# A change to a kernel

A Trainium2 kernel in Tile. Each change is traced through the code before it is run; then its result is given, and at the end why.

## The inputs

From the reference program:

~~~python
D_MODEL = 1024
BATCH = 1
SEQ = 512
DEPTH = 4
N_MIXERS = 4
N_CONV_LAYERS = (DEPTH + 3) // 4
N_HGRN_LAYERS = (DEPTH + 2) // 4
N_MLSTM_LAYERS = (DEPTH + 1) // 4
N_SB_LAYERS = DEPTH // 4
D_FF = 2816
FFN_CONV = 3
CONV_WIDTH = 31
HGRN_EXPAND = 128
HGRN_HEADS = D_MODEL // HGRN_EXPAND
HGRN_FDIM = HGRN_HEADS * HGRN_EXPAND
HGRN_VDIM = D_MODEL // HGRN_HEADS
HGRN_CHUNK = 32
MLSTM_INNER = 2 * D_MODEL
MLSTM_HEADS = 4
MLSTM_HDIM = MLSTM_INNER // MLSTM_HEADS
MLSTM_CONV = 4
MLSTM_QKV_BLOCK = 4
MLSTM_CHUNK = 64
SB_HEADS = 16
SB_HDIM = D_MODEL // SB_HEADS
SB_BLOCK = 128
DN_ALPHA = (2.0 * DEPTH) ** 0.25
DN_BETA = (8.0 * DEPTH) ** -0.25
LN_EPS = 1e-5
RMS_EPS = 1e-6
kernel_name = 'hybrid_interleaved_conditioned_trunk'
~~~

The reference program's inputs, by name, type and shape:

~~~text
x: float32 [1, 512, 1024]
c: float32 [1, 1024]
ada_w: float32 [4, 1024, 6144]
ada_b: float32 [4, 6144]
post_ln_g: float32 [4, 2, 1024]
post_ln_b: float32 [4, 2, 1024]
ffn_w_up: float32 [4, 1024, 5632]
ffn_conv_w: float32 [4, 3, 5632]
ffn_conv_b: float32 [4, 5632]
ffn_w_down: float32 [4, 2816, 1024]
cc_w_pw1: float32 [1, 1024, 2048]
cc_b_pw1: float32 [1, 2048]
cc_dw_w: float32 [1, 31, 1024]
cc_dw_b: float32 [1, 1024]
cc_ln_g: float32 [1, 1024]
cc_ln_b: float32 [1, 1024]
cc_w_pw2: float32 [1, 1024, 1024]
cc_b_pw2: float32 [1, 1024]
hg_lb_logits: float32 [4, 1024]
hg_w_in: float32 [1, 1024, 4096]
hg_norm_g: float32 [1, 128]
hg_w_out: float32 [1, 1024, 1024]
ml_w_up: float32 [1, 1024, 4096]
ml_conv_w: float32 [1, 4, 2048]
ml_conv_b: float32 [1, 2048]
ml_w_q: float32 [1, 512, 4, 4]
ml_w_k: float32 [1, 512, 4, 4]
ml_w_v: float32 [1, 512, 4, 4]
ml_w_gates: float32 [1, 6144, 8]
ml_b_gates: float32 [1, 8]
ml_norm_g: float32 [1, 2048]
ml_skip: float32 [1, 2048]
ml_w_down: float32 [1, 2048, 1024]
sb_w_qkv: float32 [1, 1024, 3072]
sb_w_out: float32 [1, 1024, 1024]
~~~

## The kernel

This version passes the check below. Parts that the changes do not touch are left out, as marked.

~~~python
import math
from contextlib import ExitStack, contextmanager
import numpy as np
import concourse.bass as bass
import concourse.tile as tile
from concourse import mybir
from concourse._compat import with_exitstack
F32 = mybir.dt.float32
F32R = mybir.dt.float32r
AF = mybir.ActivationFunctionType
ALU = mybir.AluOpType
PSUM = bass.MemoryType.PSUM
P = 128
D = 1024
T = 512
KD = D // P
NT = T // P
DEPTH = 4
D_FF = 2816
NF = D_FF // P
ALPHA = (2.0 * DEPTH) ** 0.25
LN_EPS = 1e-5
RMS_EPS = 1e-6
I32 = mybir.dt.int32
CONV_W = 31
CONV_G = 7
CONV_PE = 4 * CONV_G
HC = 32
QKS = 6
STEPS = dict(q0=-1.69, k0=-0.87, z0=-0.6, z1=-0.39, s0=-0.19, w0=0.2, s1=0.3, w1=0.5, m0=1.13)
# ... lines 31 to 40 stand in the diff
CB = 4
FB = 4
WBUFS = 3
TAIL = 3
HEAD = 3
C_CONVW, C_CONVB, C_ADAB, C_PG, C_PB, C_MIX = 0, 132, 176, 224, 240, 256
def pack_up(w):
    k, n = w.shape
    return w.reshape(k // P, P, n // P, P).transpose(2, 1, 0, 3).reshape(n // P, P, (k // P) * P)
def pack_down(w):
    k, n = w.shape
    a = w.reshape(k // (2 * P), 2, P, n // T, T)
    return a.transpose(3, 0, 2, 1, 4).reshape((n // T) * (k // (2 * P)), P, 2 * T)
def cols(v):
    return v.reshape(-1, P).T
def pack(inp):
    a = {k: np.asarray(v) for k, v in inp.items()}
    o = {}
    o["x"] = a["x"].reshape(T, D)
    o["c"] = a["c"].reshape(1, D)
    o["ident"] = np.eye(P, dtype=np.float32)
    for i in range(DEPTH):
        o[f"ada{i}"] = a["ada_w"][i].T.reshape(48, P, D)
        mix = []
# ... lines 65 to 67 left out
        elif i == 1:
            mix = [cols(a["hg_lb_logits"].reshape(-1))]
        elif i == 2:
            mix = [cols(a["ml_conv_w"][0].reshape(-1)), cols(a["ml_conv_b"][0]), cols(a["ml_norm_g"][0]),
                   cols(a["ml_skip"][0])]
        par = np.concatenate(
            [cols(a["ffn_conv_w"][i].reshape(-1)), cols(a["ffn_conv_b"][i]), cols(a["ada_b"][i]),
             cols(a["post_ln_g"][i].reshape(-1)), cols(a["post_ln_b"][i].reshape(-1))] + mix, axis=1)
# ... lines 76 to 83 left out
    dw = np.zeros((CONV_PE, D), np.float32)
# ... lines 85 to 88 left out
    o["hqf"] = pack_up(w[:, :2 * D])
    o["hv"] = pack_down(w[:, 2 * D:3 * D])
    o["hg"] = pack_up(w[:, 3 * D:])
# ... lines 92 to 113 left out
    o["sqk"] = pack_up(w[:, :2 * D])
    o["sv"] = pack_down(w[:, 2 * D:])
# ... lines 116 to 120 left out
class Trunk:
    def __init__(self, ctx, tc, ins, out):
        self.ctx, self.tc, self.nc, self.ins, self.out = ctx, tc, tc.nc, ins, out
        nc = self.nc
        E = ctx.enter_context
        self.const = E(tc.tile_pool(name="const", bufs=1))
        self.wp = E(tc.tile_pool(name="wp", bufs=2))
        self.xp = E(tc.tile_pool(name="xp", bufs=1))
        self.sp = E(tc.tile_pool(name="sp", bufs=2))
        self.ps = E(tc.tile_pool(name="ps", bufs=1, space=PSUM))
# ... lines 131 to 139 left out
        self.sbc = self.const.tile([P, D], F32, name="sbc")
        cb = self.wp.tile([P, D], F32, tag="raw", bufs=3, name="cb")
        nc.sync.dma_start(out=cb, in_=ins["c"].broadcast_to([P, D]))
        nc.scalar.activation(out=self.sbc, in_=cb, func=AF.Silu)
        self.X = [self.xp.tile([P, D], F32, name=f"X{t}") for t in range(NT)]
        self.par = {}
# ... lines 146 to 152 left out
        self.late = 0
# ... lines 154 to 158 left out
    def begin_layer(self, i):
        nc = self.nc
        w = self.ins[f"par{i}"].shape[1]
        par = self.sp.tile([P, 368], F32, tag="par", name=f"par{i}")
        nc.sync.dma_start(out=par[:, :w], in_=self.ins[f"par{i}"])
        self.par[i] = par
        ab = self.sp.tile([P, 48], F32, tag="adab", name=f"adab{i}")
        nc.vector.tensor_copy(ab, par[:, C_ADAB:C_ADAB + 48])
        nc.vector.tensor_scalar(out=ab[:, 8:24], in0=ab[:, 8:24], scalar1=1.0, scalar2=None, op0=ALU.add)
        nc.vector.tensor_scalar(out=ab[:, 32:48], in0=ab[:, 32:48], scalar1=1.0, scalar2=None, op0=ALU.add)
# ... lines 169 to 174 left out
        for j in js:
            self.ada_q.append((i, j, ab, ac))
    def ada_unit(self, pool, bufs):
        nc = self.nc
        i, j, ab, ac = self.ada_q.pop(0)
        raw = pool.tile([P, D], F32, tag="araw", bufs=bufs, name=f"ada{i}_{j}")
        nc.sync.dma_start(out=raw, in_=self.ins[f"ada{i}"][j])
        nc.vector.tensor_tensor_reduce(out=raw, in0=raw, in1=self.sbc, scale=1.0, scalar=ab[:, j:j + 1],
                                       op0=ALU.mult, op1=ALU.add, accum_out=ac[:, j:j + 1])
    def fill(self, n=1):
        for _ in range(n):
            if self.apool is not None and self.ada_q:
# ... lines 187 to 189 left out
    def behind(self):
        with ExitStack() as es:
            for z in self.chain or ():
                es.enter_context(self.tc.issue_after(z.ins))
# ... lines 194 to 198 left out
    def unit(self, w, u, name, gate=None, rowc=None, pool=None, bufs=WBUFS, prio=WPRIO, into=None):
        nc = self.nc
        pool = pool or self.wp
        with self.tc.high_priority(offset=prio):
            raw = self.wp.tile([P, D], F32, tag="raw", bufs=3, name=f"r_{name}_{u}")
            nc.sync.dma_start(out=raw, in_=w[u])
            if gate is not None:
                r = raw.rearrange("p (a c) -> p a c", a=2)
                gr = gate.rearrange("p (a c) -> p a c", a=1).broadcast_to([P, 2, T])
                if rowc is None:
                    nc.vector.tensor_tensor(out=r, in0=r, in1=gr, op=ALU.mult)
                else:
                    nc.vector.scalar_tensor_tensor(out=r, in0=r, scalar=rowc, in1=gr, op0=ALU.mult, op1=ALU.mult)
            return self.parts(raw, f"{name}_{u}", pool, bufs, into)
    def parts(self, raw, name, pool=None, bufs=WBUFS, into=None):
        nc = self.nc
        pool = pool or self.wp
        tile_ = into or (lambda tag, nm: pool.tile([P, D], F32R, tag=tag, bufs=bufs, name=nm))
        hi = tile_("whi", f"wh_{name}")
# ... lines 218 to 221 left out
    def bank(self, name, tag="mm"):
        b = self.turn[tag].pop(0)
        self.turn[tag].append(b)
        return self.ps.tile([P, T], F32, tag=f"bank{b}", name=name)
    @contextmanager
    def together(self, *ready):
        traced = self.nc.cur_bb.bb.instructions
        n = len(traced)
        with self.tc.manual_schedule(engines={mybir.EngineType.PE}), self.tc.high_priority(offset=GPRIO):
# ... lines 231 to 237 left out
    def up_mm(self, ps, hl, c0, c1, ks=range(KD)):
# ... lines 239 to 244 left out
    def up_head(self, w, us, name):
        hl = {}
        for u in us:
            hl[u] = self.unit(w, u, name)
            self.pre[u] = self.bank(f"p_{name}_{u}")
# ... lines 250 to 252 left out
        self.late = 3
    def up(self, w, u, name, fills=1):
        if u in self.pre:
            ps = self.pre.pop(u)
        else:
            if self.late:
                self.late -= 1
                with self.behind():
                    hl = self.unit(w, u, name)
            else:
                hl = self.unit(w, u, name)
            ps = self.bank(f"p_{name}_{u}")
# ... lines 265 to 267 left out
    def ring(self, pool, src, name, keep=False, slots=None):
        nc = self.nc
        memo = {}
        def act(k, h):
            key = k if keep else (k, h)
            if key not in memo:
                with self.tc.high_priority(offset=WPRIO):
                    if slots:
                        ah, al = slots(k)
                    else:
                        ah = pool.tile([P, T], F32R, tag="ah", bufs=8, name=f"{name}h{k}_{h}")
                        al = pool.tile([P, T], F32R, tag="al", bufs=8, name=f"{name}l{k}_{h}")
# ... lines 280 to 284 left out
    def down(self, w, nk, act, name, halves, evict, head=0, tail=0, gate=None, rowc=None, early=0, turn=None, spare=None):
        npair = nk // 2
        def load(h, kp, into=None):
            return self.unit(w, h * npair + kp, name, None if gate is None else gate[:, h * T:(h + 1) * T], rowc, into=into)
        def mm(bank, h, t, kp, hl, first, last):
            for a in range(2):
# ... lines 291 to 293 left out
                for n, (l, r) in enumerate(((ah, wh), (al, wh), (ah, wl))):
                    self.nc.tensor.matmul(bank, l[:, ts_], r, start=(kp == first and a == n == 0),
                                          stop=(kp == last and a == 1 and n == 2))
        if early:
            hls = [load(0, kp) for kp in range(early)]
            for t0 in (0, 2):
                banks = [self.bank(f"pe_{name}_{t0 + t}") for t in range(2)]
                for kp in range(early):
                    for t in range(2):
                        mm(banks[t], 0, t0 + t, kp, hls[kp], 0, early - 1)
                for t in range(2):
                    evict(0, t0 + t, banks[t], True)
            self.psum(**turn)
        for h in range(halves):
            banks = [self.bank(f"p_{name}_{h}_{t}") for t in range(NT)]
            k0 = early if h == 0 else 0
            nh = head if h == 0 else 0
            nt = tail if h == halves - 1 else 0
            end = npair - 1
            hls = [load(h, kp) for kp in range(k0, nh)]
            for t0 in (0, 2):
                for kp in range(k0, nh):
                    for t in (t0, t0 + 1):
                        mm(banks[t], h, t, kp, hls[kp], k0, end)
            for kp in range(max(nh, k0), npair - nt):
                hl = load(h, kp)
                for t in range(NT):
                    mm(banks[t], h, t, kp, hl, k0, end)
            hls = [load(h, kp, spare if kp > npair - nt else None) for kp in range(npair - nt, npair)]
            for t in range(NT):
# ... lines 324 to 335 stand in the diff
                ts_ = slice(t * P, (t + 1) * P)
                wh, wl = (z[:, a * T:(a + 1) * T] for z in hl)
                for n, (l, r) in enumerate(((ah, wh), (al, wh), (ah, wl))):
                    self.nc.tensor.matmul(bank, l[:, ts_], r, start=(kp == first and a == n == 0),
                                          stop=(kp == last and a == 1 and n == 2))
        for h, kps in early:
            hls = [load(h, kp) for kp in kps]
            for t0 in (0, 2):
                banks = [self.bank(f"pe_{name}_{h}_{t0 + t}") for t in range(2)]
                for kp, hl in zip(kps, hls):
                    for t in range(2):
                        mm(banks[t], h, t0 + t, kp, hl, kps[0], kps[-1])
                    if kp == kps[-1]:
                        for t in range(2):
                            evict(h, t0 + t, banks[t], True)
                    yield
        banks = [self.bank(f"p_{name}_0_{t}") for t in range(NT)]
        for kp in bridge:
            hl = load(0, kp)
# ... lines 355 to 361 stand in the diff
                for kp, hl in zip(left[h], hls[h]):
                    mm(bank, h, t, kp, hl, left[h][0] if h else bridge[0], left[h][-1])
                evict(h, t, bank)
    def gate_rows(self, ep, i, which, tag="tr"):
        nc = self.nc
        gc = self.adac[i][:, (16 if which == 0 else 40):]
        gb = ep.tile([P, D], F32, name=f"gate{i}_{which}")
        if not (which == 1 and i):
            for q in range(2):
                dg = self.sp.tile([P, T], F32, tag="u", bufs=4, name=f"dg{i}_{which}_{q}")
                for j in range(4):
                    nc.vector.tensor_scalar(out=dg[:, j * P:(j + 1) * P], in0=self.ident,
                                            scalar1=gc[:, 4 * q + j:4 * q + j + 1], scalar2=None, op0=ALU.mult)
                ps = self.bank(f"gb{i}_{which}_{q}", tag)
                nc.tensor.matmul(ps, self.onesr.bitcast(F32), dg, start=True, stop=True)
                nc.scalar.copy(gb[:, q * T:(q + 1) * T], ps)
            return gb
        name = f"dg{i}_{which}"
        raw = self.wp.tile([P, D], F32, tag="raw", bufs=3, name=f"r_{name}")
# ... lines 381 to 384 left out
        for q in range(2):
            ps = self.bank(f"gb{i}_{which}_{q}", tag)
# ... lines 387 to 390 left out
    def post_rows(self, i, which, tile):
        nc = self.nc
        rows = []
        for n in ("png", "pnb"):
            r = tile(f"{n}{i}_{which}")
            nc.sync.dma_start(out=r, in_=self.ins[f"{n}{i}"][which:which + 1, :].broadcast_to([P, D]))
            rows.append(r)
        return rows
    def settle(self):
        nc = self.nc
        if self.due is None:
            return
        g, b = self.post_rows(*self.due, lambda n: self.wp.tile([P, D], F32, tag="raw", bufs=3, name=n))
        self.due = None
        for t in range(NT):
            nc.vector.tensor_tensor(out=self.X[t], in0=self.X[t], in1=g, op=ALU.mult)
            nc.vector.tensor_tensor(out=self.X[t], in0=self.X[t], in1=b, op=ALU.add)
    def mod_cols(self, i, which, prev):
# ... lines 409 to 411 left out
        sc = ac[:, (8 if which == 0 else 32):][:, :KD]
        if prev is None:
            return sc, sh
# ... lines 415 to 417 left out
        GB = self.sp.tile([P, 2 * KD], F32, tag="GB", name=f"GB{i}_{which}")
        nc.vector.tensor_tensor(out=GB[:, :KD], in0=g, in1=sc, op=ALU.mult)
        nc.vector.tensor_tensor(out=GB[:, KD:], in0=b, in1=sc, op=ALU.mult)
        nc.vector.tensor_tensor(out=GB[:, KD:], in0=GB[:, KD:], in1=sh, op=ALU.add)
        return GB[:, :KD], GB[:, KD:]
    def new_h(self, name):
        self.hh = self.xp.tile([P, KD, T], F32R, tag="hh", name=f"hh_{name}")
        self.hl = self.xp.tile([P, KD, T], F32R, tag="hl", name=f"hl_{name}")
    def make_h(self, n, t, G, B, name):
        nc = self.nc
        ts_ = slice(t * P, (t + 1) * P)
        for q in range(2):
            ps = self.trbank(f"tr_{name}_{t}_{q}")
# ... lines 431 to 433 left out
            hf = self.sp.tile([P, 4, P], F32, tag="u", bufs=4, name=f"hf_{name}_{t}_{q}")
            for j in range(4):
# ... lines 436 to 439 left out
                else:
                    nc.vector.tensor_scalar(out=hf[:, j, :], in0=ps[:, j * P:(j + 1) * P], scalar1=G[:, k:k + 1],
                                            scalar2=B[:, k:k + 1], op0=ALU.mult, op1=ALU.add)
# ... lines 443 to 446 left out
    def first_h(self, i, w=None, us=(), name=None):
        nc, tc = self.nc, self.tc
        G, B = self.mod_cols(i, 0, None)
        self.new_h("first")
        with tc.tile_pool(name="start", bufs=1, side="right", reuse_waits="tile") as st:
            hl = []
            for u in us:
                self.pre[u] = self.bank(f"p_{name}_{u}")
            for k in range(KD):
# ... lines 456 to 466 left out
                if k < len(us):
                    hl.append(self.unit(w, us[k], name, pool=st, bufs=len(us), prio=0))
                    self.up_mm(self.pre[us[k]], hl[k], 0, T, range(k + 1))
    def sub_end(self, ep, i, which, nxt, bias=None, gate=None, due=True):
        nc = self.nc
        name = f"{i}{which}"
        assert self.due is None or not due
        if gate is None:
            gate = self.gate_rows(ep, i, which)
        if nxt is None:
            pg, pb = self.post_rows(i, which, lambda n: ep.tile([P, D], F32, name=n))
# ... lines 478 to 480 left out
        if bias is not None:
            nc.vector.tensor_tensor(out=bias, in0=bias, in1=gate, op=ALU.mult)
            for t in range(NT):
                nc.vector.scalar_tensor_tensor(out=self.X[t], in0=self.X[t], scalar=ALPHA, in1=bias, op0=ALU.mult, op1=ALU.add)
            alpha = 1.0
        if nxt is not None:
            G, B = self.mod_cols(nxt[0], nxt[1], (i, which))
        st = {}
        begun = set()
        def evict(h, t, ps, partial=False):
            hs = slice(h * T, (h + 1) * T)
            a = 1.0 if (h, t) in begun else alpha
            if partial:
                begun.add((h, t))
                nc.vector.scalar_tensor_tensor(out=self.X[t][:, hs], in0=self.X[t][:, hs], scalar=a, in1=ps,
                                               op0=ALU.mult, op1=ALU.add)
                return
            if h == 0:
                st[t] = self.sp.tile([P, 2, 6], F32, tag="st", bufs=4, name=f"st_{name}_{t}")
            X = self.X[t]
            nc.vector.scalar_tensor_tensor(out=X[:, hs], in0=X[:, hs], scalar=a, in1=ps, op0=ALU.mult, op1=ALU.add)
# ... lines 502 to 505 left out
            if nxt is None:
                for q in range(2):
# ... lines 508 to 510 left out
                    nc.vector.scalar_tensor_tensor(out=X[:, hs], in0=X[:, hs], scalar=mv[:, 2:3], in1=pb[:, hs],
                                                   op0=ALU.mult, op1=ALU.add)
# ... lines 513 to 518 left out
        return gate, evict
    def rstd(self, st, name):
# ... lines 521 to 523 left out
        nc.vector.tensor_scalar(out=mv[:, 1:2], in0=mv[:, 1:2], scalar1=LN_EPS, scalar2=None, op0=ALU.add)
# ... lines 525 to 528 left out
    def normalise(self, o, x, mv, split=True):
        nc = self.nc
        for q in range(2):
            hs = slice(q * T, (q + 1) * T)
            if q == 0 and split:
                nc.vector.tensor_scalar(out=o[:, hs], in0=x[:, hs], scalar1=mv[:, 2:3], scalar2=mv[:, 3:4],
                                        op0=ALU.mult, op1=ALU.add)
            else:
                nc.scalar.activation(out=o[:, hs], in_=x[:, hs], func=AF.Identity, scale=mv[:, 2:3], bias=mv[:, 3:4])
    def conformer(self, nxt):
# ... lines 539 to 547 left out
        with tc.tile_pool(name="cf", bufs=1, reuse_waits="tile") as op, ExitStack() as es, \
                tc.tile_pool(name="cd", bufs=1, space=bass.MemoryType.DRAM) as dr:
            par = op.tile([P, 288], F32, name="cpar")
            nc.sync.dma_start(out=par, in_=ins["cpar"])
            tm = op.tile([P, NT, D], F32, name="tm")
            st = [op.tile([P, KD, 6], F32, name=f"cst{t}") for t in range(NT)]
            cf = es.enter_context(tc.tile_pool(name="cg", bufs=1, reuse_waits="tile"))
# ... lines 555 to 568 left out
            for j in range(KD):
# ... lines 570 to 575 left out
                nc.vector.scalar_tensor_tensor(out=u[:, pad:pad + T], in0=pa, scalar=bp1(j), in1=sg, op0=ALU.add, op1=ALU.mult)
# ... lines 577 to 593 left out
                nc.vector.tensor_scalar(out=o, in0=u[:, :T], scalar1=dww(0, j), scalar2=dwb(j), op0=ALU.mult, op1=ALU.add)
                for tap in range(1, nd):
                    nc.vector.scalar_tensor_tensor(out=o, in0=u[:, tap:tap + T], scalar=dww(tap, j), in1=o,
                                                   op0=ALU.mult, op1=ALU.add)
                nc.vector.tensor_tensor(out=o, in0=pc, in1=o, op=ALU.add)
# ... lines 599 to 601 left out
            es.close()
            cf = es.enter_context(tc.tile_pool(name="ch", bufs=1, reuse_waits="tile"))
# ... lines 604 to 608 left out
            for j in range(KD):
# ... lines 610 to 614 left out
                us.append(v)
            bias = cf.tile([P, D], F32, name="bpw2")
            nc.sync.dma_start(out=bias, in_=ins["bpw2"].broadcast_to([P, D]))
            gate, evict = self.sub_end(cf, i, 0, nxt, bias)
            act = self.ring(cf, us, "cu", keep=True)
            self.down(ins["pw2"], KD, act, "pw2", 2, evict, tail=TAIL, gate=gate,
                      spare=lambda tag, nm: cf.tile([P, D], F32R, tag="tw", bufs=4, name=nm))
    def hgrn(self, nxt):
# ... lines 623 to 625 left out
        par = self.par[i]
        with tc.tile_pool(name="hg", bufs=1, reuse_waits="tile") as op, ExitStack() as es:
            og = [op.tile([P, T], F32, name=f"og{k}") for k in range(H)]
            ng = op.tile([P, 1], F32, name="hng")
            nc.sync.dma_start(out=ng, in_=ins["hng"])
            vs = es.enter_context(ExitStack())
            vp = vs.enter_context(tc.tile_pool(name="hv", bufs=1, side="right", reuse_waits="tile"))
            hp = es.enter_context(tc.tile_pool(name="hh", bufs=1, reuse_waits="tile"))
            rst = hp.tile([P, T], F32, name="rst")
# ... lines 635 to 640 left out
            lb = hp.tile([P, 8, H], F32, name="lb")
            mx, sm = lb[:, 4, :], lb[:, 5, :]
# ... lines 643 to 648 left out
            nc.vector.tensor_tensor(out=sm, in0=lb[:, 0, :], in1=lb[:, 1, :], op=ALU.add)
            for l in range(2, DEPTH):
                nc.vector.tensor_tensor(out=sm, in0=sm, in1=lb[:, l, :], op=ALU.add)
            nc.vector.reciprocal(out=sm, in_=sm)
            for l in range(i + 1):
                nc.vector.tensor_tensor(out=lb[:, l, :], in0=lb[:, l, :], in1=sm, op=ALU.mult)
            cum = lb[:, 6, :]
            nc.vector.tensor_copy(cum, lb[:, 0, :])
            for l in range(1, i + 1):
                nc.vector.tensor_tensor(out=cum, in0=cum, in1=lb[:, l, :], op=ALU.add)
            nc.vector.tensor_tensor(out=cum, in0=cum, in1=lb[:, 0, :], op=ALU.subtract)
            oml = lb[:, 7, :]
            nc.vector.tensor_scalar(out=oml, in0=cum, scalar1=-1.0, scalar2=1.0, op0=ALU.mult, op1=ALU.add)
            v = [[vp.tile([P, T], F32, tag="va", bufs=8, name=f"hv{t}_{h}") for h in range(2)] for t in range(NT)]
            def put_v(h, t, ps):
# ... lines 664 to 669 stand in the diff
            NC = T // HC
            c3 = lambda ap: ap.rearrange("p (n c) -> p n c", c=HC)
            at = lambda ap, x: c3(ap)[:, :, x:x + 1]
            bc = lambda ap: ap.broadcast_to([P, NC, HC])
            pj, SG, run = {}, {}, {}
            def project_q(hd):
                pq = self.up(ins["hqf"], hd, "hqf", fills=0)
                E, Q = wt("E", hd, 1), wt("Q", hd, QB)
                nc.scalar.activation(out=E, in_=pq, func=AF.Sigmoid)
                nc.vector.tensor_tensor(out=Q, in0=pq, in1=E, op=ALU.mult)
                pj[hd] = Q,
            def project_f(hd):
                pf = self.up(ins["hqf"], H + hd, "hqf", fills=0)
                F, K, G = wt("F", hd, QB), wt("K", hd, QB), wt("G", hd, QB)
                nc.scalar.activation(out=F, in_=pf, func=AF.Sigmoid)
# ... lines 685 to 688 left out
                pj[hd] += F, K, G
            def open_gate(hd):
                pg = self.up(ins["hg"], hd, "hg", fills=0)
                SG[hd] = vp.tile([P, T], F32, tag="SG", bufs=3, name=f"SG{hd}")
# ... lines 693 to 695 left out
            def decay(hd, Q, F, K, G):
                nc.scalar.activation(out=F, in_=F, func=AF.Ln)
                nc.scalar.activation(out=G, in_=G, func=AF.Ln)
                nc.vector.tensor_tensor(out=F, in0=F, in1=G, op=ALU.add)
                B = wt("B", hd, 1)
                nc.vector.tensor_tensor_scan(out=B, data0=rst, data1=F, initial=0.0, op0=ALU.mult, op1=ALU.add)
                ex = hp.tile([P, 3, NC], F32, tag="ex", bufs=2, name=f"ex{hd}")
                fl = lambda z: ex[:, z, :].rearrange("p (n c) -> p n c", c=1)
                bl, br = at(B, HC - 1), at(B, HC // 2 - 1)
                nc.vector.tensor_tensor(out=fl(2), in0=bl, in1=br, op=ALU.subtract)
                nc.vector.tensor_copy(fl(0), br)
                nc.vector.tensor_copy(fl(1), bl)
                nc.scalar.activation(out=ex, in_=ex, func=AF.Exp)
                QP, KP, QD, KD_ = wt("QP", hd), wt("KP", hd), wt("QD", hd), wt("KD", hd)
                nc.vector.tensor_tensor(out=c3(G), in0=c3(B), in1=bc(br), op=ALU.subtract)
                nc.scalar.activation(out=B, in_=G, func=AF.Exp)
                nc.vector.tensor_tensor(out=QP, in0=Q, in1=B, op=ALU.mult)
                nc.scalar.activation(out=F, in_=G, func=AF.Exp, scale=-1.0)
                nc.vector.tensor_tensor(out=KP, in0=K, in1=F, op=ALU.mult)
                nc.vector.tensor_tensor(out=c3(KD_), in0=c3(KP), in1=bc(fl(2)), op=ALU.mult)
                nc.vector.tensor_tensor(out=c3(QD), in0=c3(QP), in1=bc(fl(0)), op=ALU.mult)
                return QP, KP, QD, KD_, ex[:, 1, :]
            def mix(hd, stag, QP, KP, QD, KD_, dec):
                pk = self.bank(f"hkz{hd}", "sc")
# ... lines 720 to 726 left out
                    bs = slice(b * P, (b + 1) * P)
                    nc.tensor.matmul(pS[:, bs], KP[:, bs], QP[:, bs], start=True, stop=True)
                sT = wt("sT", hd)
                nc.vector.tensor_tensor(
                    out=sT.bitcast(I32).rearrange("p (b t) -> p b t", b=NT),
                    in0=pS.bitcast(I32).rearrange("p (b t) -> p b t", b=NT),
                    in1=msk.rearrange("p (b t) -> p b t", b=1).broadcast_to([P, NT, P]), op=ALU.bitwise_and)
                vh = [v[b][hd // 4][:, (hd % 4) * P:(hd % 4 + 1) * P] for b in range(NT)]
                yield
                pv = [self.bank(f"hkv{hd}_{r}", "kv") for r in range(4)]
                for b in range(NT):
                    bs = slice(b * P, (b + 1) * P)
                    for r in range(4):
                        if 4 * b + r < NC - 1:
                            rs = slice(32 * r, 32 * r + 32)
# ... lines 742 to 752 stand in the diff
                    bs = slice(b * P, (b + 1) * P)
                    nc.tensor.matmul(po[:, bs], sT[:, bs], vh[b], start=(b == 0), stop=False)
                yield
                for n in range(NC):
                    b, r = divmod(n, 4)
                    nc.tensor.matmul(po[32 * r:32 * r + 32, b * P:(b + 1) * P], QD[:, n * HC:(n + 1) * HC], Ss[n],
                                     start=False, stop=(b == NT - 1), tile_position=(0, 32 * r))
                sq = wt("sT", f"sq{hd}")
                nc.scalar.activation(out=sq, in_=po, func=AF.Square)
                ms = hp.tile([P, 8], F32, tag="ms", bufs=2, name=f"ms{hd}")
                nc.vector.tensor_reduce(out=ms[:, 0:4], in_=sq.rearrange("p (b d) -> p b d", b=NT),
                                        axis=mybir.AxisListType.X, op=ALU.add)
                nc.vector.tensor_scalar(out=ms[:, 0:4], in0=ms[:, 0:4], scalar1=1.0 / P, scalar2=RMS_EPS,
                                        op0=ALU.mult, op1=ALU.add)
                nc.gpsimd.tensor_tensor(out=ms[:, 4:8], in0=ms[:, 0:4], in1=self.mhalf[:, 0:4], op=ALU.pow)
                ob = wt("ob", hd, 1)
                for b in range(NT):
                    nc.scalar.mul(ob[:, b * P:(b + 1) * P], po[:, b * P:(b + 1) * P], ms[:, 4 + b:5 + b])
                yield
                pt = self.bank(f"hot{hd}", "sc")
                for b in range(NT):
                    nc.tensor.transpose(pt[:, b * P:(b + 1) * P], ob[:, b * P:(b + 1) * P], self.ident)
                nc.vector.tensor_tensor(out=og[hd], in0=pt, in1=SG[hd], op=ALU.mult)
                yield
            def decays(pr, act):
                if act is not None:
# ... lines 779 to 792 stand in the diff
                a, b = 2 * pr, 2 * pr + 1
                end = pr == H // 2 - 1
                us = [(project_q, a), (project_f, a), (open_gate, a), (project_q, b), (project_f, b), (open_gate, b)]
                if end:
                    us = us[:2] + us[3:5] + [us[2], us[5]]
                for z, (fn, hd) in enumerate(us):
                    todo.append((6 * pr + z, lambda fn=fn, hd=hd: last.update(x=fn(hd))))
                d = 6 * pr + (4 if end else 6)
                todo.append((d - 0.1, lambda pr=pr, end=end: decays(pr, None if end else last["x"])))
                for hd, ts_ in ((a, HA_END if end else HA), (b, HB_END if end else HB)):
                    for z, t in enumerate(ts_):
                        todo.append((d + t + 0.001 * z, lambda hd=hd: next(run[hd])))
            for z in range(6):
                todo.append((6 * H // 2 + z / 2, lambda: next(dn)))
            todo.sort(key=lambda x: x[0])
            with tc.manual_schedule(engines={mybir.EngineType.PE}):
                for _, fn in todo:
# ... lines 810 to 815 stand in the diff
    def mlstm(self, nxt):
        nc, tc, ins = self.nc, self.tc, self.ins
        i = 2
        H, DH, NM = 4, 512, 16
        par = self.par[i]
        cw = lambda tap, m: par[:, C_MIX + tap * NM + m:C_MIX + tap * NM + m + 1]
        cb, ngc, skc = ((lambda m, o=o: par[:, C_MIX + o + m:C_MIX + o + m + 1]) for o in (64, 80, 96))
        offs = [0, 512, 896, 1152]
        with tc.tile_pool(name="mx", bufs=1, reuse_waits="tile") as mp, \
                tc.tile_pool(name="md", bufs=1, space=bass.MemoryType.DRAM) as dr:
            xc = [mp.tile([P, T], F32, name=f"xc{m}") for m in range(NM)]
            with tc.tile_pool(name="ma", bufs=1, reuse_waits="tile") as ap:
                vd = [dr.tile([2, P, D], F32, name=f"mvd{h}") for h in range(H)]
                Sr = [ap.tile([P, 1280], F32, name=f"Sr{h}") for h in range(H)]
                self.psum(mm="012", at="34", sm="5", tr="67")
# ... lines 831 to 843 left out
                pG = self.bank("mgates", "sm")
# ... lines 845 to 849 left out
                def scores(hd, ys):
                    for sb in range(NT):
                        n = T - sb * P
                        ps = self.bank(f"ms{hd}_{sb}", "at")
# ... lines 854 to 863 left out
                gate = self.gate_rows(mp, i, 0)
                for hd in range(H):
# ... lines 866 to 869 left out
                    for q in range(4):
# ... lines 871 to 875 left out
                        if m == 3:
                            self.turn["at"].append(2)
                        nc.scalar.activation(out=o, in_=px, func=AF.Identity, scale=cw(3, m), bias=cb(m))
                        for s in (1, 2, 3):
                            nc.vector.scalar_tensor_tensor(out=o[:, s:], in0=px[:, :T - s], scalar=cw(3 - s, m),
                                                           in1=o[:, s:], op0=ALU.mult, op1=ALU.add)
# ... lines 882 to 898 left out
                        if q % 2 == 0:
                            ys.append([ap.tile([P, w], F32R, tag=n, bufs=2, name=f"{n}{m}")
                                       for n, w in (("whi", D), ("wlo", D), ("ph", 1280), ("pl", 1280))])
                        xh, xl, yh, yl = (z[:, q % 2 * T:(q % 2 + 1) * T] for z in ys[-1])
                        wh, wl = (z[:, D + q % 2 * P:D + (q % 2 + 1) * P] for z in ys[-1][2:])
# ... lines 904 to 915 left out
                        vs = ap.tile([P, T], F32, tag="y", bufs=4, name=f"mvs{m}")
                        nc.scalar.copy(vs, ps)
                        for u in range(2):
                            nc.sync.dma_start(out=vd[hd][u].rearrange("p (b c) -> p b c", b=2)[:, :, q * P:(q + 1) * P],
                                              in_=vs[:, 2 * u * P:2 * (u + 1) * P].rearrange("p (b c) -> p b c", b=2))
# ... lines 921 to 928 left out
                    if hd == 1:
                        self.settle()
                gs = self.sp.tile([P, T], F32, tag="u", bufs=4, name="gs")
                nc.scalar.copy(gs, pG)
                u4 = lambda nm: self.sp.tile([P, T], F32, tag="u", bufs=4, name=nm)[0:4, :]
                gi, gf, ga = u4("gi"), u4("gf"), u4("ga")
                gb = ap.tile([P, 32 + 4 * P], F32, tag="bd", bufs=1, name="gb")[0:4, 0:T]
                for z, dst in ((0, gi), (1, gf)):
                    ps = self.trbank(f"mg{z}")
                    nc.tensor.matmul(ps[0:4, :], msel[:, 4 * z:4 * z + 4], gs, start=True, stop=True)
                    nc.vector.tensor_scalar(out=dst, in0=ps[0:4, :], scalar1=bg[:, z:z + 1], scalar2=None, op0=ALU.add)
# ... lines 940 to 944 left out
                nc.vector.tensor_tensor_scan(out=ga, data0=on4, data1=gf, initial=0.0, op0=ALU.mult, op1=ALU.add)
                nc.vector.tensor_tensor(out=gi, in0=gi, in1=ga, op=ALU.subtract)
                nc.vector.tensor_tensor_scan(out=gb, data0=on4, data1=gi, initial=0.0, op0=ALU.mult, op1=ALU.max)
                nc.vector.tensor_tensor(out=ga, in0=ga, in1=gb, op=ALU.add)
# ... lines 949 to 957 left out
                self.turn["at"].append(5)
                scores(H - 1, ys)
                for hd in range(H):
# ... lines 961 to 963 left out
                    for sb in range(NT):
                        n = T - sb * P
                        e = self.sp.tile([P, T], F32, tag="u", bufs=4, name=f"me{hd}_{sb}")
                        nc.vector.tensor_scalar(out=e[:, :n], in0=pM[:, sb * P:], scalar1=cols_[:, 0, sb, hd:hd + 1],
                                                scalar2=0.0, op0=ALU.add, op1=ALU.min)
# ... lines 969 to 975 left out
                    for sb in range(NT):
                        for z in (ph, pl):
                            nc.tensor.matmul(pd[:, sb * P:], self.onesr, z[:, offs[sb]:offs[sb] + T - sb * P],
                                             start=(sb == 0 and z is ph), stop=(sb == NT - 1 and z is pl))
                    rc = ap.tile([P, 4, NT], F32, tag="rc", bufs=2, name=f"rc{hd}")
                    ju = self.sp.tile([P, T], F32, tag="u", bufs=4, name=f"ju{hd}")[:, 0:P]
                    for t in range(NT):
                        nc.vector.tensor_tensor_reduce(out=ju, in0=pd[:, t * P:(t + 1) * P], in1=self.ident, scale=1.0, scalar=0.0,
                                                       op0=ALU.mult, op1=ALU.add, accum_out=rc[:, 2, t:t + 1])
# ... lines 985 to 987 left out
                    vu = [self.unit(vd[hd], u, f"mv{hd}", pool=ap, bufs=2) for u in range(2)]
                    hn = [ap.tile([P, DH], F32, tag="y", bufs=4, name=f"hn{hd}_{t}") for t in range(NT)]
                    for t in range(NT):
                        pn = self.bank(f"mn{hd}_{t}", "at")
# ... lines 992 to 996 left out
                        st = self.sp.tile([P, 2, 6], F32, tag="st", bufs=4, name=f"mst{hd}_{t}")
                        mv = self.sp.tile([P, 4], F32, tag="mv", bufs=4, name=f"mmv{hd}_{t}")
# ... lines 999 to 1002 left out
                        nc.vector.tensor_scalar(out=mv[:, 1:2], in0=mv[:, 1:2], scalar1=LN_EPS, scalar2=None, op0=ALU.add)
# ... lines 1004 to 1008 left out
                    for q in range(4):
# ... lines 1010 to 1014 left out
                        nc.vector.scalar_tensor_tensor(out=xc[m], in0=pt, scalar=ngc(m), in1=xc[m], op0=ALU.mult, op1=ALU.add)
# ... lines 1016 to 1020 left out
            with tc.tile_pool(name="mb", bufs=1, reuse_waits="tile") as bp:
                self.psum(mm="012345", tr="67")
                gate, evict = self.sub_end(bp, i, 0, nxt, gate=gate)
                self.down(ins["mdn"], NM, self.ring(bp, xc, "mu"), "mdn", 2, evict, tail=TAIL, gate=gate,
                          spare=lambda tag, nm: bp.tile([P, D], F32R, tag="tw", bufs=4, name=nm))
    def stick(self, nxt):
# ... lines 1027 to 1030 left out
        with tc.tile_pool(name="so", bufs=1, reuse_waits="tile") as op, ExitStack() as es:
            so = []
            kp = es.enter_context(tc.tile_pool(name="sk", bufs=1, reuse_waits="tile"))
            v = [kp.tile([P, D], F32, name=f"sv{t}") for t in range(NT)]
            last = []
            def put_v(h, t, ps):
                last.append(nc.scalar.copy(v[t][:, h * T:(h + 1) * T], ps))
            hid = lambda k, h: (self.hh[:, k, :], self.hl[:, k, :])
            self.down(ins["sv"], KD, hid, "sv", 2, put_v, head=HEAD)
            self.settle()
# ... lines 1041 to 1051 left out
            with tc.issue_after(last[-1].ins):
                nc.scalar.preload_act_table_set("natural_log_exp_and_others")
            gate = self.gate_rows(op, i, 0, "mm")
            free = [(kp, f"n{j}") for j in range(QKS)] + [(op, f"o{j}") for j in range(2 * KD)]
            def slot(name, keep=False):
                s = next(f for f in free if not keep or f[0] is op)
# ... lines 1058 to 1061 left out
            def drop(name):
                s = z_slot.pop(name)
                free.insert(sum(f[0] is kp for f in free) if s[0] is kp else len(free), s)
# ... lines 1065 to 1091 left out
            def scores(p, hh, qs, ks, kx):
                zt = kp.tile([P, 1280], F32, tag="zt", bufs=ZTB, name=f"zt{p}{hh}")
                for g, (s0, s1) in enumerate(seg):
                    zb = self.bank(f"z{g}_{p}{hh}", "z")
                    for sb in range(NT):
                        lo, hi = max(s0, offs[sb]), min(s1, offs[sb] + T - sb * P)
                        if lo < hi:
                            t0 = sb * P + lo - offs[sb]
                            for kk in (ks, kx):
                                nc.tensor.matmul(zb[:, lo - s0:hi - s0], kk[hh][:, sb * P:(sb + 1) * P],
                                                 qs[hh][:, t0:t0 + hi - lo], start=(kk is ks), stop=(kk is kx))
# ... lines 1103 to 1106 left out
            def softplus(p, hh, zt):
# ... lines 1108 to 1113 left out
                nc.vector.scalar_tensor_tensor(out=sp_, in0=zt, scalar=0.0, in1=sp_, op0=ALU.max, op1=ALU.add)
# ... lines 1115 to 1119 left out
            def weigh(p, hh, zt, sh, sl):
                cb = [self.bank(f"c{g}_{p}{hh}", "c") for g in range(3)]
                ct = [cb[0], cb[1][:, 0:384], cb[2][:, 0:256], cb[1][:, 384:512]]
                for sb in ORD:
                    n = T - sb * P
                    for sc in range(sb, NT):
                        o = (sc - sb) * P
                        for part in (sh, sl):
                            nc.tensor.matmul(ct[sb][:, o:n], negu if sc == sb else negone,
                                             part[:, offs[sc]:offs[sc] + T - sc * P],
                                             start=(sc == sb and part is sh), stop=(sc == NT - 1 and part is sl))
                    g = (0, None, 2, 1)[sb]
                    if g is not None:
                        s_ = slice(*seg[g])
                        nc.vector.tensor_tensor(out=zt[:, s_], in0=cb[g][:, :seg[g][1] - seg[g][0]], in1=zt[:, s_],
                                                op=ALU.add)
# ... lines 1136 to 1139 left out
            def mix(p, av):
                po = self.bank(f"so{p}", "z")
                for sb in range(NT):
                    n = T - sb * P
                    for hh in range(2):
                        c = (2 * p + hh) * HD
                        nc.tensor.matmul(po[HD * hh:HD * hh + HD, sb * P:], v[sb][:, c:c + HD], av[hh][:, offs[sb]:offs[sb] + n],
                                         start=(sb == 0), stop=(sb == NT - 1), tile_position=(0, HD * hh))
                so.append([slot(f"so{z}{p}", True) for z in "hl"])
                nc.scalar.copy(so[p][0], po)
                nc.vector.tensor_tensor(out=so[p][1], in0=po, in1=so[p][0].bitcast(F32), op=ALU.subtract)
            qk, zt, sp = {}, {}, {}
            def step(n, p):
# ... lines 1153 to 1163 left out
                else:
                    mix(p, [zt[p, 0], zt[p, 1]])
            for _, n, p in sorted((p + o, n, p) for p in range(KD) for n, o in STEPS.items()):
                step(n, p)
            es.close()
            op = es.enter_context(tc.tile_pool(name="sf", bufs=1, reuse_waits="tile"))
            gate, evict = self.sub_end(op, i, 0, nxt, gate=gate)
            self.down(ins["swo"], KD, lambda k, h: so[k], "swo", 2, evict, tail=TAIL, gate=gate,
                      early=3, turn=dict(mm="012345", tr="67"),
                      spare=lambda tag, nm: op.tile([P, D], F32R, tag="tw", bufs=4, name=nm))
    def ffn(self, i, nxt):
        nc, tc = self.nc, self.tc
        par = self.par[i]
        up_w, dn_w = self.ins[f"fup{i}"], self.ins[f"fdn{i}"]
        with tc.tile_pool(name=f"g{i}", bufs=1, reuse_waits="tile") as gp:
            gs = [gp.tile([P, T], F32, name=f"g{i}_{j}") for j in range(NF)]
            self.apool, self.abufs = gp, FB
            self.flush(i, 40)
            def conv(ps, m, nm):
                o = self.sp.tile([P, T], F32, tag="u", bufs=4, name=f"{nm}{i}_{m}")
                w = [par[:, C_CONVW + tap * 44 + m:C_CONVW + tap * 44 + m + 1] for tap in range(3)]
                nc.scalar.activation(out=o, in_=ps, func=AF.Identity, scale=w[2], bias=par[:, C_CONVB + m:C_CONVB + m + 1])
                for s in (1, 2):
                    nc.vector.scalar_tensor_tensor(out=o[:, s:], in0=ps[:, :T - s], scalar=w[2 - s], in1=o[:, s:],
                                                   op0=ALU.mult, op1=ALU.add)
                return o
            self.up_head(up_w, [0, NF, 1], f"f{i}")
            for j in range(NF):
                pg = self.up(up_w, j, f"f{i}")
                cg = conv(pg, j, "cg")
                pv = self.up(up_w, NF + j, f"f{i}", fills=2 if j < 4 else 1)
                cv = conv(pv, NF + j, "cv")
                nc.scalar.activation(out=cg, in_=cg, func=AF.Silu)
                nc.vector.tensor_tensor(out=gs[j], in0=cg, in1=cv, op=ALU.mult)
                if j == 10:
                    self.settle()
                if j == NF - 4:
                    gate = self.gate_rows(gp, i, 1)
            self.flush(99, 0)
            self.apool = None
            gate, evict = self.sub_end(gp, i, 1, nxt, gate=gate)
            self.down(dn_w, NF, self.ring(gp, gs, f"gr{i}"), f"d{i}", 2, evict, tail=TAIL, gate=gate,
                      spare=lambda tag, nm: gp.tile([P, D], F32R, tag="araw", bufs=FB, name=nm))
@with_exitstack
def trunk_kernel(ctx, tc, ins, out, layers=range(DEPTH), parts=("mix", "ffn")):
    k = Trunk(ctx, tc, ins, out)
    todo = [(i, w) for i in layers for w in (0, 1) if ("mix", "ffn")[w] in parts]
    started = set()
    for n, (i, w) in enumerate(todo):
        nxt = todo[n + 1] if n + 1 < len(todo) else None
        for l in ([i] if w == 0 and n > 0 else (i, i + 1) if w == 1 else (i,)):
            if l not in started and l in list(layers):
                started.add(l)
                k.begin_layer(l)
        if n == 0:
# ... lines 1219 to 1222 left out
            else:
                with tc.tile_pool(name="start", bufs=1, reuse_waits="tile") as st:
                    k.flush(i, 48, st, 8)
                G, B = k.mod_cols(i, w, None)
# ... lines 1227 to 1233 left out
def launch(inputs, **kw):
# ... lines 1235 to 1240 left out
    out = nc.dram_tensor("out_0_dram", (T, D), F32, kind="ExternalOutput").ap()
# ... lines 1242 to 1244 left out
    return r.results[0]["out_0_dram"].reshape(1, T, D)
def kernel(**inputs):
    return launch(inputs)
~~~

## The check

Each version is built for the chip and then run in the instruction-level simulator with its race detector on. The run must end, and the outputs must be finite and agree with the reference within bounds. A version can fail by a data race, a semaphore race, a deadlock, NaN or inf, wrong values, a read of memory that it has not written, or a refusal by the build. The simulator fills memory that was never written with NaN and refuses most reads of bytes that still belong to an earlier tile. Tile gives a tile its slot at its first write; tiles of one tag take their slots in the order in which the code first writes them, while other ready work may be reordered; a deadlock over slots is found when the kernel is built.

## Change 1, to the kernel above

~~~diff
--- before.py
+++ after.py
@@ -31,10 +31,11 @@
 ORD = (0, 1, 3, 2)
 WPRIO = 150
 GPRIO = 40
-HA = (1.5, 1.5, 2.5, 2.5, 3.5, 4.5)
-HB = (2.52, 3.52, 3.53, 4.9, 4.9, 5.9)
-HA_END = (1.5, 1.5, 2.5, 2.5, 3.5, 4.5)
-HB_END = (2.52, 3.52, 3.53, 4.9, 4.9)
+HA = (1.6, 1.7, 2.3, 2.6, 4.3, 5.8)
+HB = (2.4, 3.1, 4.32, 5.4, 6.3, 8.0)
+HA_END = (1.5, 1.5, 2.2, 2.7, 3.7, 4.7)
+HB_END = (2.22, 2.8, 3.72, 4.8, 4.9)
+SPRIO = 200
 SB = 15
 QB = 3
 ZTB, SPB, SHB, SLB = 4, 2, 1, 1
@@ -324,12 +325,12 @@
                 for q, kp in enumerate(range(npair - nt, npair)):
                     mm(banks[t], h, t, kp, hls[q], k0, end)
                 evict(h, t, banks[t])
-    def down_late(self, w, nk, act, name, evict, early, bridge, gate=None, rowc=None):
+    def down_late(self, w, nk, act, name, evict, early, bridge, gate=None, rowc=None, spare=None):
         npair = nk // 2
         left = [[kp for kp in range(npair) if not any(h == z and kp in k for z, k in early)] for h in range(2)]
         left[0] = [kp for kp in left[0] if kp not in bridge]
-        def load(h, kp):
-            return self.unit(w, h * npair + kp, name, None if gate is None else gate[:, h * T:(h + 1) * T], rowc)
+        def load(h, kp, into=None):
+            return self.unit(w, h * npair + kp, name, None if gate is None else gate[:, h * T:(h + 1) * T], rowc, into=into)
         def mm(bank, h, t, kp, hl, first, last):
             for a in range(2):
                 ah, al = act(2 * kp + a, h)
@@ -355,7 +356,8 @@
             for t in range(NT):
                 mm(banks[t], 0, t, kp, hl, bridge[0], left[0][-1])
         yield
-        hls = [[load(h, kp) for kp in left[h]] for h in range(2)]
+        last = [(h, kp) for h in range(2) for kp in left[h]][-2:]
+        hls = [[load(h, kp, spare if (h, kp) in last else None) for kp in left[h]] for h in range(2)]
         for t in range(NT):
             for h in range(2):
                 bank = self.bank(f"p_{name}_1_{t}") if h else banks[t]
@@ -664,6 +666,7 @@
                 nc.scalar.copy(v[t][h], ps)
             hid = lambda k, h: (self.hh[:, k, :], self.hl[:, k, :])
             self.down(ins["hv"], KD, hid, "hv", 2, put_v, head=HEAD)
+            self.settle()
             self.psum(mm="01", sc="2", kv="3456", sm="7")
             def wt(tag, hd, bufs=2):
                 return hp.tile([P, T], F32, tag=tag, bufs=bufs, name=f"{tag}{hd}")
@@ -742,11 +745,12 @@
                             nc.tensor.matmul(pv[r][:, bs], kt[rs, bs], vh[b][rs, :], start=True, stop=True,
                                              tile_position=(32 * r, 0))
                 Ss = [S0]
-                for n in range(NC - 1):
-                    Sn = hp.tile([P, P], F32, tag="S", bufs=SB, name=f"S{hd}_{n}")
-                    nc.vector.scalar_tensor_tensor(out=Sn, in0=Ss[n], scalar=dec[:, n:n + 1],
-                                                   in1=pv[n % 4][:, n // 4 * P:(n // 4 + 1) * P], op0=ALU.mult, op1=ALU.add)
-                    Ss.append(Sn)
+                with tc.high_priority(offset=SPRIO):
+                    for n in range(NC - 1):
+                        Sn = hp.tile([P, P], F32, tag="S", bufs=SB, name=f"S{hd}_{n}")
+                        nc.vector.scalar_tensor_tensor(out=Sn, in0=Ss[n], scalar=dec[:, n:n + 1],
+                                                       in1=pv[n % 4][:, n // 4 * P:(n // 4 + 1) * P], op0=ALU.mult, op1=ALU.add)
+                        Ss.append(Sn)
                 yield
                 po = self.bank(f"ho{hd}", "sm")
                 for b in range(NT):
@@ -779,14 +783,16 @@
                     with tc.issue_after(act.ins):
                         nc.scalar.preload_act_table_set("natural_log_exp_and_others")
                 for hd in (2 * pr, 2 * pr + 1):
-                    run[hd] = mix(hd, "sc" if hd % 2 else "sm", *decay(hd, *pj.pop(hd)))
-                if pr == 1:
-                    self.settle()
+                    with tc.high_priority(offset=SPRIO + 100 if act is None else 0):
+                        dec = decay(hd, *pj.pop(hd))
+                    run[hd] = mix(hd, "sc" if hd % 2 else "sm", *dec)
             gate, evict = self.sub_end(op, i, 0, nxt, gate=self.gate_rows(op, i, 0, "mm"), due=False)
             free = [(tag, QB) for _ in range(QB) for tag in "QFKG"] + [("QP", 2), ("QP", 2), ("KP", 2), ("KP", 2)]
             slot = lambda k: [hp.tile([P, T], F32R, tag=tag, bufs=n, name=f"hos{k}{tag}") for tag, n in free[2 * k:2 * k + 2]]
+            late = {}
             dn = self.down_late(ins["hwo"], KD, self.ring(None, og, "ho", keep=True, slots=slot), "hwo", evict,
-                                [(1, (0, 1, 2))], (0, 1, 2), gate=gate, rowc=ng)
+                                [(1, (0, 1)), (0, (0,))], (1, 2), gate=gate, rowc=ng,
+                                spare=lambda tag, nm: late["p"].tile([P, D], F32R, tag="tw", bufs=4, name=nm))
             todo = []
             last = {}
             for pr in range(H // 2):
@@ -810,6 +816,8 @@
                     fn()
             self.due = i, 0
             next(run[H - 1])
+            vs.close()
+            late["p"] = es.enter_context(tc.tile_pool(name="hw", bufs=1, side="right", reuse_waits="tile"))
             self.psum(mm="345601", tr="27")
             for _ in dn:
                 pass
~~~

### Trace

1. The diff in order.
 - Constants: `HA`, `HB`, `HA_END` and `HB_END` get new times, and `SPRIO = 200` is new. They set the trace order of the `mix` stages of eight heads, and with it PE order and the use of banks 2 to 7.
 - `down_late` gains `spare`; its `load` gains `into`; the last two loads of `left` go to `spare`.
 - `self.settle()` moves from `decays` at `pr == 1` to just after `self.down(ins["hv"], ...)`. It touches `X` and tag `raw`.
 - The `Sn` loop is traced under `high_priority(offset=SPRIO)` (tag `S`, 15 slots).
 - `decay` is traced under a raised priority for the last pair only.
 - The early list becomes `[(1, (0, 1)), (0, (0,))]`, the bridge `(1, 2)`.
 - `vs.close()` and a new pool `hw` on the right come before the last `psum` call.

2. How many stages does `mix` have? The printed yields are five: after `vh`, after the `Ss` loop, after the first `po` loop, after `ob`, after `og`. `HA` holds six times, and `HB_END` holds five plus the later `next(run[H - 1])`. Six `next` calls without StopIteration need a sixth yield, which can only be in lines 720 to 726, before the `pS` matmuls. So the stages are: 1 `pk`; 2 `pS`, `sT`; 3 `pv`, `S`; 4 `po` opened with `sT`; 5 `po` finished with `QD`, then `sq` and `ob`; 6 `pt` and `og`.

3. Which banks? `self.psum(mm="01", sc="2", kv="3456", sm="7")`. `pk` and `pt` name "sc", `pv` names "kv", `po` names "sm". `stag` is "sc" for odd heads and "sm" for even heads. The line that allocates `pS` is left out; `pk`, `pv`, `po` and `pt` are allocated in print with fixed classes, so `stag` has only the hidden lines to serve, where `pS` must be allocated. `bank` returns a tile of tag `bank7`, and `ps` has `bufs=1`: one slot. A new tile there must wait for every accessor of the old one.

4. First trip, pr = 0, d = 6. Head 0: 7.6, 7.7, 8.3, 8.6, 10.3, 11.8. Head 1: 8.4, 9.1, 10.32, 11.4, 12.3, 14.0. Bank 7 sees `pS`0 at 7.7, `po`0 from 8.6 to 10.3, `po`1 from 11.4 to 12.3. Head 1's `pS` is in bank 2. No use falls inside an open `po`. Tag `S`: head 0 reads its states at 10.3, and head 1 writes from 10.32, so the 15 slots turn over in order.

5. Middle trip, pr = 1, d = 12. Head 2's `pS` is at 13.7, after `po`1 ended at 12.3. `po`2 is 14.6 to 16.3 and `po`3 is 17.4 to 18.3. The pr = 2 pair starts at d = 18: `pS`4 at 19.7, `po`4 from 20.6 to 22.3. Ordinary pairs follow one another cleanly, with 1.4 units between a `po` end and the next `pS`.

6. Is the last pair equally clear? Its d is `6 * pr + (4 if end else 6)` = 18 + 4 = 22, not 24. Head 6 by `HA_END`: 23.5, 23.501, 24.202, 24.703, 25.704, 26.705. Head 5 (pr = 2, d = 18) by the new `HB`: 20.4, 21.101, 22.322, 23.403, 24.304, 26.005. After `todo.sort`, the order on bank 7 is:
 - 23.403: head 5 stage 4, `nc.tensor.matmul(po[:, bs], sT[:, bs], vh[b], start=(b == 0), stop=False)`;
 - 23.501: head 6 stage 2, `nc.tensor.matmul(pS[:, bs], KP[:, bs], QP[:, bs], start=True, stop=True)`, with `stag` "sm" as 6 is even;
 - 24.304: head 5 stage 5, the `QD` matmuls into the same `po`, then `sq` and `ob` reading it.
 With the old `HB`, head 5's stages 4 and 5 both stood at 22.9, before 23.5, so the bank was free.

7. Can anything reorder those? The loop runs in `with tc.manual_schedule(engines={mybir.EngineType.PE})`, so PE keeps traced order. `pS`6's first write needs `po`5 released. That release needs head 5's `QD` matmuls, which follow `pS`6 in PE order, and the ACT reads that depend on them. PE waits for an event that only a later PE instruction can bring. Raised priority on DVE work has no bearing on PE. The cycle closes.

8. Could `pS`6 have a second place? `turn["sm"]` is a list of the one bank 7 until `self.psum(mm="345601", tr="27")`, which comes after the loop. No printed line between appends to it. The cycle stands.

9. Other tags around the tail. `ob` has one slot: `ob`5 is written at 24.304 and read at 26.005, and `ob`6 is written at 25.704. Only ACT waits there, and head 5's stage 6 does not wait on `ob`6, so this is a delay. `S`6 at 24.202 precedes head 5's reads at 24.304 in trace order; those are DVE writes waiting on PE reads. PE needs `S`6 only at 25.704, so there is no separate cycle from it.

10. Bank 2: `pk`6 at 23.5, `pt`4 at 23.805, `pk`7 at 24.22, `pS`7 at 24.801, `pt`5 at 26.005. Each tile is written within a single stage and drained by another engine, so none is left open across another's write.

11. `down_late` counts. The early list yields 2×2 + 2×1 = 6 times, matching the six `next(dn)` calls. `left[0]` = [3] and `left[1]` = [2, 3]. Half 0 sums kp 0 early, 1 and 2 in the bridge, 3 at the end; half 1 sums 0 and 1 early, 2 and 3 at the end. Every kp appears once, `start` falls on 0 in the early groups and on `bridge[0]` = 1 or on 2 in the later ones, and partial evictions mark `begun` so ALPHA is applied once. `last` is (1,2) and (1,3): four `tw` tiles for `bufs=4`.

12. Is `late["p"]` set before use? The sixth `next(dn)` stops at the last early yield; the spare loads run only in `for _ in dn`, after the assignment. `vs.close()` follows `next(run[H - 1])`, which reads `SG` last; `v` was read by then as well. The name and the bytes are in order.

13. `settle` now precedes `sub_end` and every eviction, so `X` gets its gain and bias before the residual add, and `due` is cleared before `self.due = i, 0`. The values agree.

14. Weighing. Step 6 gives a slot cycle on bank 7 that every schedule meets, since PE order is fixed; it is found when the kernel is built, before any run. The remaining doubt is the hidden line that allocates `pS`, which the `stag` argument all but settles. The forecast is a deadlock at the handover from head 5 to head 6.

Verdict before the run: it deadlocks (chance of passing: 9 in 100).

### Result

The version deadlocked.

~~~text
DeadlockException: Deadlock detected!
Tile par3_13804 (needed by I-13805, InstDMACopy from kernel.py::164) is waiting for a slot of tag 'par' of pool 'sp' (bufs=2); all of that tag's slots are held by par1_1827, par2_7373.
Tile SG7_6666 (needed by I-6667, InstActivation from kernel.py::696) is waiting for a slot of tag 'SG' of pool 'hv' (bufs=3); all of that tag's slots are held by SG4_5905, SG5_6163, SG6_6556.
Tile wh_hwo_1_7052 (needed by I-7053, InstTensorCopy from kernel.py::219) is waiting for a slot of tag 'whi' of pool 'wp' (bufs=3); all of that tag's slots are held by wh_hwo_0_6954, wh_hwo_4_6697, wh_hwo_5_6704.
Tile hS6_6681 (needed by I-6682, InstMatmult from kernel.py::731) is waiting for a slot of tag 'bank7' of pool 'ps' (bufs=1); all of that tag's slots are held by ho5_6669.
Tile r_hwo_6_7126 (needed by I-7127, InstDMACopy from kernel.py::205) is waiting for a slot of tag 'raw' of pool 'wp' (bufs=3); all of that tag's slots are held by r_hwo_1_7049, r_hwo_2_7080, r_hwo_3_7119.
Tile QD7_6516 (needed by I-6524, InstTensorTensor from kernel.py::719) is waiting for a slot of tag 'QD' of pool 'hh' (bufs=2); all of that tag's slots are held by QD5_6211, QD6_6495.
If the tiles on a line above must be live at the same time, raise bufs= for their tag or give some of them another tag.
  line 1255, in kernel: return launch(inputs)
  line 1250, in launch: with tile.TileContext(nc) as tc:
~~~

## Trying a fix

Step 6 found this fault: `hS6`, waiting for `bank7`, is head 6's `pS` at 23.501, and `ho5` is head 5's `po`, open from 23.403 to 24.304. A repair needs another bank for that `pS`. Moving `po`5's end ahead instead fails: `ob5` waits for `pt`4 at 23.805.

~~~diff
--- before.py
+++ after.py
@@ -786,5 +786,5 @@
                     with tc.high_priority(offset=SPRIO + 100 if act is None else 0):
                         dec = decay(hd, *pj.pop(hd))
-                    run[hd] = mix(hd, "sc" if hd % 2 else "sm", *dec)
+                    run[hd] = mix(hd, "sc" if hd % 2 or act is None else "sm", *dec)
             gate, evict = self.sub_end(op, i, 0, nxt, gate=self.gate_rows(op, i, 0, "mm"), due=False)
             free = [(tag, QB) for _ in range(QB) for tag in "QFKG"] + [("QP", 2), ("QP", 2), ("KP", 2), ("KP", 2)]
~~~

Only the last pair passes `act` as None, so head 6's `pS` joins head 7's in bank 2, in the order `pk`6, `pS`6, `pt`4, each drained by another engine. Bank 7 then holds `po`5 to 24.304, `po`6 from 24.703, `po`7 from 26.8. `ob6` waits for `pt`5 at 26.005, still before `po`7. The new load is one more tile in bank 2. A second fault in the unbuilt tail or the `hw` pool is the remaining doubt. Chance of passing: 86 in 100.

The patched version passed the check.

The pass confirms that moving head 6's `pS` to bank 2 cures the fault, and bears out the guess that the left-out `pS` line uses `stag`; the patched version was not run on a chip. It gives up that tile's separation from `pk` and `pt`. "A repair needs another bank" is too strong: by the code, a `pS` time past 24.304, with stage 3 still after it, is another place. "Moving `po`5's end ahead instead fails" was not run; it holds while `pt`4 stays at 23.805.

## Why change 1 failed

The deciding rule comes from the code and the message: a tile cannot take a slot whose holder still awaits later work of the same ordered engine. The code fixes that order with `todo.sort` and `manual_schedule`. Before the change these lines were protected by the old `HB`: head 5's stages 4 and 5 both stood at 22.9, before head 6's scores.

On a chip. The build stops while the instructions are being ordered, so no program exists and nothing reaches a chip.

The trace in hindsight. Steps 6 and 7 decided it, with step 8 closing off a second bank. The bank classes, the six yields of the early list and the four `tw` tiles also hold on a recount.

Steps 2 and 3 rested on left-out lines: a sixth yield, and `pS` allocated under `stag`. The message and the passing patch bear out the second. The trace named no second fault. Its closures of the late pool, the moved `settle` and the `down_late` split fit the patched version, which keeps those lines and passed. Step 9's closures on `ob` and on `S`6 at 24.202 fit it too, since the patch leaves all stage times as the change set them.

To carry over. When stage times of interleaved heads change under a fixed PE order, sort the times at the handover into the pair with its own constants, and check that no tile is first written by PE in a bank whose present tile still needs a later PE instruction, either for its own matmuls or for a drain on another engine that waits for one.
